# A change to a kernel

A Trainium2 kernel in Tile for eight cores. Each change is traced through the code before it is run; then its result is given, and at the end why.

## The inputs

From the reference program:

~~~python
D_MODEL = 1024
BATCH = 1
SEQ = 512
DEPTH = 1
HEAD_DIM = 64
N_HEADS_FOX = 8
N_HEADS_DSA = 8
N_IDX_HEADS = 8
IDX_DIM = 64
TOPK_MAX = 256
Q_BLOCK = 128
N_BUCKETS = 32
MAX_DISTANCE = 128
D_FF = 2816
EPS = 1e-6
NEG_INF = -1e30
FOX_W = N_HEADS_FOX * HEAD_DIM
DSA_W = N_HEADS_DSA * HEAD_DIM
IDX_Q_W = N_IDX_HEADS * IDX_DIM
IN_SPLITS = (FOX_W, FOX_W, FOX_W, N_HEADS_FOX,
             DSA_W, HEAD_DIM, HEAD_DIM,
             IDX_Q_W, IDX_DIM, N_IDX_HEADS,
             D_MODEL, D_MODEL)
IN_WIDTH = 3 * FOX_W + N_HEADS_FOX + DSA_W + 2 * HEAD_DIM + IDX_Q_W + IDX_DIM + N_IDX_HEADS + 2 * D_MODEL
kernel_name = "hybrid_fox_dsa_macaron_gated"
_drawn_inputs = setup_float32
def setup_float32(seed: int = 0) -> dict:
    key = jax.random.key(0)
    ks = jax.random.split(key, 24)
    f32 = jnp.float32
    def dense(k, fan_in, fan_out):
        return jax.random.normal(k, (fan_in, fan_out), f32) * fan_in ** -0.5
    def gain(k, n):
        return 1.0 + 0.02 * jax.random.normal(k, (n,), f32)
    return {
        "x": jax.random.normal(ks[0], (BATCH, SEQ, D_MODEL), f32),
        "ffn1_norm": gain(ks[1], D_MODEL),
        "ffn1_w_gate": dense(ks[2], D_MODEL, D_FF),
        "ffn1_w_up": dense(ks[3], D_MODEL, D_FF),
        "ffn1_w_down": dense(ks[4], D_FF, D_MODEL),
        "mix_norm": gain(ks[5], D_MODEL),
        "w_in": dense(ks[6], D_MODEL, IN_WIDTH),
        "b_forget": 1.0 + 0.1 * jax.random.normal(ks[7], (N_HEADS_FOX,), f32),
        "fox_q_norm": gain(ks[8], HEAD_DIM),
        "fox_k_norm": gain(ks[9], HEAD_DIM),
        "dsa_q_norm": gain(ks[10], HEAD_DIM),
        "dsa_k_norm": gain(ks[11], HEAD_DIM),
        "rel_bias": 0.5 * jax.random.normal(ks[12], (N_BUCKETS, N_HEADS_DSA), f32),
        "w_branch_a": dense(ks[13], FOX_W, D_MODEL),
        "w_branch_b": dense(ks[14], DSA_W, D_MODEL),
        "w_out": dense(ks[15], D_MODEL, D_MODEL),
        "ffn2_norm": gain(ks[16], D_MODEL),
        "ffn2_w_gate": dense(ks[17], D_MODEL, D_FF),
        "ffn2_w_up": dense(ks[18], D_MODEL, D_FF),
        "ffn2_w_down": dense(ks[19], D_FF, D_MODEL),
    }
def setup_float32(seed=0):
    import zlib
    import numpy as np
    out = dict(_drawn_inputs(seed))
    spreads = {}
    factors = {'ffn1_norm': 4.753,
     'mix_norm': 4.041,
     'b_forget': 4.808,
     'fox_q_norm': 8.0,
     'fox_k_norm': 8.0,
     'dsa_q_norm': 8.0,
     'dsa_k_norm': 8.0,
     'ffn2_norm': 7.522,
     'rel_bias': 3.072}
    for name, (base, spread) in spreads.items():
        noise = np.random.default_rng([zlib.crc32(name.encode()), seed]).standard_normal(out[name].shape)
        drawn = base * np.exp(spread * noise) if base else spread * noise
        out[name] = __import__('jax').numpy.asarray(drawn.astype(out[name].dtype))
    for name, factor in factors.items():
        out[name] = (out[name] * factor).astype(out[name].dtype)
    return out
def setup_inputs():
    return {k: jnp.asarray(v).astype(jnp.bfloat16) for k, v in setup_float32(0).items()}
~~~

## The kernel

This version passes the check below. Parts that the changes do not touch are left out, as marked.

~~~python
import math
from contextlib import ExitStack
import numpy as np
import ml_dtypes
from concourse import mybir
import concourse.bass as bass
dt = mybir.dt
A = mybir.AluOpType
AF = mybir.ActivationFunctionType
X = mybir.AxisListType.X
F32, F16, BF, FR = dt.float32, dt.float16, dt.bfloat16, dt.float32r
GROUPS = [list(range(8))]
AX = ("core_a", "core_b", "hbm")
EPS = 1e-6
WARM = 6
ET = mybir.EngineType
KO = (0, 2, 4, 6, 1, 3, 5, 7)
MT = [(0, 128), (128, 128), (256, 96)]
NEG = -1e30
def input_shard_spec():
    s = {}
    for n in ("ffn1", "ffn2"):
        s[n + "_w_gate"] = (None, AX)
        s[n + "_w_up"] = (None, AX)
        s[n + "_w_down"] = (AX, None)
    return s
def _bucket(rel):
    relf = np.maximum(rel, 1).astype(np.float32)
    large = 16 + (np.log(relf / np.float32(16)) / np.float32(math.log(8.0)) * np.float32(16)).astype(np.int32)
    large = np.minimum(large, 31)
    return np.where(rel < 16, rel, large)
# ... lines 32 to 70 left out
class Arena:
    def __init__(self, pool, limit):
        self.pool, self.limit, self.placed = pool, limit, []
    def __call__(self, name, shape, dtype, s, e):
        n = int(np.prod(shape[1:])) * {F32: 4, FR: 4, F16: 2, BF: 2}[dtype]
        n = (n + 31) // 32 * 32
        busy = sorted((o, o + m) for o, m, a, b in self.placed if not (b < s or e < a))
        off = 0
        for lo, hi in busy:
            if off + n <= lo:
                break
            off = max(off, hi)
        assert off + n <= self.limit, (name, off, n)
        self.placed.append((off, n, s, e))
        return self.pool.tile(list(shape), dtype, name=name, offset=off)
def kernel(tc, ins, outs):
    nc = tc.nc
    with tc.sbuf_pool(name="sb", bufs=1) as sb, tc.psum_pool(name="ps", bufs=1) as pp:
        _body(tc, nc, ins, outs, sb, pp)
def _body(tc, nc, ins, outs, sb, pp):
    V, S, G, T = nc.vector, nc.scalar, nc.gpsimd, nc.tensor
    al = Arena(sb, 206 * 1024)
    seq = [0]
    def bank(i):
        seq[0] += 1
        return pp.tile([128, 512], F32, name=f"bk{seq[0]}", tag=f"b{i}")
    def mm(o, l, r, start, stop):
        T.matmul(o, l, r, start=start, stop=stop, skip_group_check=True)
    d = {k: v[tuple([slice(None)] * len(v.shape))] for k, v in ins.items()}
    c_id, c_oh, c_bf, c_fm, c_im = _consts(nc)
    xr = d["x"][0]
    w_idx = al("w_idx", [128, 8, 712], BF, 0, 4)
    w_mid = al("w_mid", [128, 8, 2056], BF, 0, 4)
    w_gat = [al(f"w_gat{i}", [128, 8, 1024], BF, 2, 4) for i in range(2)]
    idt = al("idt", [128, 128], BF, 0, 9)
# ... lines 106 to 114 left out
    x_sb = [al(f"x_sb{t}", [128, 1024], BF, 0, 0) for t in range(4)]
    wg = al("wg", [128, 8, 352], BF, 0, 0)
    wu = al("wu", [128, 8, 352], BF, 0, 0)
    wd = al("wd", [128, 3, 1024], BF, 0, 1)
# ... lines 119 to 121 left out
    flip = cb[:, 1024:1152]
    identf, onesf, swapf, meanf, two_i = (cf[:, i * 128:(i + 1) * 128] for i in range(5))
    G.memset(onesf, 1.0)
    G.memset(meanf, 1.0 / 1024)
    S.preload_act_table_set("exp_and_others")
    nc.scalar.dma_start(out=idt[:], in_=c_id[:, :])
    ng1 = al("ng1", [8, 128], BF, 0, 0)
    ng2 = al("ng2", [20, 128], BF, 0, 0)
    nc.scalar.dma_start(out=ng1[:], in_=d["ffn1_norm"].rearrange("(k p) -> k p", p=128))
    xv = xr.rearrange("(t p) d -> p t d", p=128)
    for t in range(4):
        nc.sync.dma_start(out=x_sb[t][:], in_=xv[:, t, :])
    nc.sync.dma_start(out=wg[:], in_=d["ffn1_w_gate"].rearrange("(k p) f -> p k f", p=128))
    nc.sync.dma_start(out=wu[:], in_=d["ffn1_w_up"].rearrange("(k p) f -> p k f", p=128))
    bfb = al("bfb", [8, 1], BF, 0, 9)
    rb = al("rb", [64, 8], BF, 0, 0)
    G.memset(rb[:], 1.0)
    for i, n in enumerate(("mix_norm", "ffn2_norm")):
        G.dma_start(out=ng2[i * 8:(i + 1) * 8, :], in_=d[n].rearrange("(k p) -> k p", p=128))
    for i, n in enumerate(("fox_q_norm", "fox_k_norm", "dsa_q_norm", "dsa_k_norm")):
        G.dma_start(out=ng2[16 + i:17 + i, :].rearrange("o (a b) -> o a b", a=2),
                    in_=d[n].unsqueeze(0).unsqueeze(0).to_broadcast([1, 2, 64]))
    G.dma_start(out=bfb[:], in_=d["b_forget"].unsqueeze(1))
    G.dma_start(out=rb[0:32, :], in_=d["rel_bias"])
    pid = nc.sync.partition_id()
    xo = al("xo", [64, 1024], BF, 0, 1)
    nc.sync.dma_start(out=oht[:], in_=c_oh[:, bass.ds(448 - pid * 64, 576)])
    nc.sync.dma_start(out=xo[:], in_=xr[bass.ds(pid * 64, 64), :])
    for mt, (o, m) in enumerate(MT):
        nc.sync.dma_start(out=wd[0:m, mt, :], in_=d["ffn1_w_down"][o:o + m, :])
    wv = d["w_in"].rearrange("(k p) f -> p k f", p=128)
    nc.sync.dma_start(out=cb[:], in_=c_bf[:, :])
    nc.sync.dma_start(out=w_idx[:], in_=wv[:, :, 2056:2768])
    nc.sync.dma_start(out=imask[:], in_=c_im[bass.ds(pid, 1), :, :].rearrange("o p k -> (o p) k"))
    nc.sync.dma_start(out=fmask[:], in_=c_fm[bass.ds(pid, 1), :, :].rearrange("o p k -> (o p) k"))
    wa = al("wa", [128, 4, 1024], BF, 2, 6)
    wb = al("wb", [128, 4, 1024], BF, 2, 6)
    bt0 = al("bt0", [128, 4, 512], BF, 0, 1)
# ... lines 160 to 166 left out
    with tc.manual_schedule(engines={ET.PE}):
# ... lines 168 to 171 left out
        for i in range(9):
            mm(b[:], zw[:, 0:128], zw, True, True)
        wikd = al("wikd", [128, 8, 128], BF, 0, 2)
        wdkd = al("wdkd", [128, 8, 128], BF, 0, 3)
# ... lines 176 to 178 left out
        for hf in range(2):
            G.tensor_copy(wikd[:, :, hf * 64:hf * 64 + 64], w_idx[:, :, 640:704])
            G.tensor_copy(wdkd[:, :, hf * 64:hf * 64 + 64], w_idx[:, :, 0:64])
        V.tensor_copy(identf, ident)
        for h in range(2):
            G.tensor_copy(swapf[:, h * 64:h * 64 + 64], ident[:, 64 - h * 64:128 - h * 64])
        G.tensor_scalar(out=two_i, in0=ident, scalar1=2.0, scalar2=None, op0=A.mult)
        b = bank(7)
        mm(b[:, 0:8], ng1[:], ident[0:8, 0:8], True, True)
        V.tensor_copy(gcol[:, 0:8], b[:, 0:8])
        hi = [al(f"hi{k}", [128, 512], FR, 0, 0) for k in range(8)]
# ... lines 190 to 198 left out
        def sumsq(t):
            V.tensor_tensor_reduce(out=sq_j2[:], in0=x_sb[t][:], in1=x_sb[t][:], scale=1.0, scalar=0.0, op0=A.mult, op1=A.add,
                                   accum_out=ss[:, t:t + 1])
# ... lines 202 to 205 left out
        for i in range(4):
            seq[0] += 1
            pts.append(pp.tile([128, 1024], BF, name=f"pt{i}", tag=f"b{3 + i}"))
# ... lines 209 to 221 left out
        V.tensor_scalar(out=ms4, in0=ss, scalar1=1.0 / 1024, scalar2=EPS, op0=A.mult, op1=A.add)
        G.tensor_tensor(out=rs4, in0=ms4, in1=mhalf, op=A.pow)
# ... lines 224 to 259 left out
        def ep1(mt, m, pg, pu):
            i = mt % 2
            g, t_, c = tg[i][0:m, :], tt[i][0:m, :], tcn[i][0:m, :]
            V.tensor_tensor(out=g, in0=pg[0:m, :], in1=R1f[0:m, :], op=A.mult)
            tanhs.append(S.activation(out=t_, in_=g, func=AF.Tanh, scale=0.5))
            V.tensor_tensor(out=c, in0=pu[0:m, :], in1=R1f[0:m, :], op=A.mult)
            V.tensor_tensor(out=c, in0=c, in1=g, op=A.mult)
            V.scalar_tensor_tensor(out=ah[mt][0:m, :], in0=t_, scalar=1.0, in1=c, op0=A.add, op1=A.mult)
        gb = [[bank(i) for i in ((0, 1), (2, 7))[mt]] for mt in range(2)]
        def part(mts, w):
            for k in KO:
                for mt in mts:
                    o, m = MT[mt]
                    mm(gb[mt][w][0:m, :], wr[w][:, k, o:o + m], hi[k][:], k == KO[0], k == KO[7])
# ... lines 274 to 285 left out
    tscr = nc.dram_tensor("tscr", [8, 576], BF)
    with tc.manual_schedule(engines={ET.SP}):
        nc.sync.dma_start(out=tscr[:, :], in_=tsb[:])
        nc.sync.dma_start(out=w_mid[:, :, 512:1024], in_=wv[:, :, 512:1024])
        for h in range(8):
            src = tscr[h:h + 1, 0:512]
            src = bass.AP(src.tensor, src.offset, [[1, 64], [1, 512]])
            nc.sync.dma_start(out=bt0[(h % 2) * 64:(h % 2) * 64 + 64, h // 2, :], in_=src)
        nc.sync.dma_start(out=w_mid[:, :, 1536:2056], in_=wv[:, :, 1536:2056])
    qbdF = al("qbdF", [128, 4, 128], F16, 1, 5)
    qbdD = al("qbdD", [128, 4, 128], F16, 1, 5)
    G.memset(qbdF[:], 0.0)
    G.memset(qbdD[:], 0.0)
    Q = [al(f"Q{i}", [128, 8, 128 if i < 3 else 64], F32, 0, 1) for i in range(5)]
    IKA = al("IKA", [128, 8, 128], F16, 0, 4)
    KA = al("KA", [128, 8, 320], F16, 0, 5)
    VA = al("VA", [128, 4, 576], F16, 0, 5)
    CUM = al("CUM", [40, 8, 64], BF, 0, 5)
    P = [al(f"P{i}", [128, 8, 128 if i < 3 else 64], F32, 1, 1) for i in range(5)]
    x1T = al("x1T", [128, 8, 64], F32, 1, 6)
    xg = al("xg", [128, 8, 64], F32, 1, 2)
    xh = al("xh", [128, 8, 64], F16, 1, 4)
    xl = al("xl", [128, 8, 64], F16, 1, 2)
    sq = al("sq", [128, 8, 64], F32, 1, 2)
    with tc.collective(replica_groups=GROUPS, shared_outs=[t[:] for t in Q] + [IKA[:], KA[:], VA[:], CUM[:]], sems=9) as cc:
        def xch(i, o, src, **kw):
            n = cc.remote_dma_broadcast_einops(o, src, remote_sem=cc.sems[i], **kw)
            cc.wait_inc(cc.sems[i], n, acquire=[o])
        def fin(ct, b):
            n = ct // 2 if ct < 6 else ct - 3
            o = P[n][:].rearrange("p s (c t) -> p s c t", c=2)[:, :, ct % 2, :] if ct < 6 else P[n][:]
            (V.tensor_copy if ct % 2 else S.copy)(o, b[:].rearrange("p (s t) -> p s t", s=8))
            if ct % 2 or ct == 6:
                xch(n, Q[n][:], P[n][:], rearrange="R p S f -> S p R f")
        def down(ct, b, mts):
            for mt in mts:
                m = MT[mt][1]
                mm(b[:], wdr[0:m, mt, ct * 128:(ct + 1) * 128], ah[mt][0:m, :], mt == 0, mt == 2)
        with tc.manual_schedule(engines={ET.PE}):
            bs = [bank(i) for i in (0, 1, 2, 7, 5, 6, 3, 4)]
            for ct in range(6):
# ... lines 327 to 337 left out
        def late(after, *loads):
            for t, _, _ in loads:
                G.tensor_copy(t, after)
            for _, o, i in loads:
                nc.sync.dma_start(out=o, in_=i)
        wo_v = d["w_out"].rearrange("(k p) f -> p k f", p=128)
        def late_v():
            S.copy(w_gat[0][0:1, 0, 512:513], vx[0:1, 0:1])
            loads = [(w_gat[0][:, :, 512:1024], wv[:, :, 3280:3792]),
                     (w_gat[1][:], wv[:, :, 3792:4816]), (wo[:], wo_v),
                     (wb[:], d["w_branch_b"].rearrange("(k p) f -> p k f", p=128)),
                     (wg2[:], d["ffn2_w_gate"].rearrange("(k p) f -> p k f", p=128)),
                     (wu2[:], d["ffn2_w_up"].rearrange("(k p) f -> p k f", p=128))]
            for o, i in loads:
                nc.sync.dma_start(out=o, in_=i)
        def middle():
            bI, bM, bK = bank(0), bank(4), bank(1)
            for t in (w_mid[0:1, 0, 0:1], wa[0:1, 0, 0:1]):
                V.tensor_copy(t, P[4][0:1, 0, 0:1])
            nc.sync.dma_start(out=w_mid[:, :, 0:512], in_=wv[:, :, 0:512])
            nc.sync.dma_start(out=wa[:], in_=d["w_branch_a"].rearrange("(k p) f -> p k f", p=128))
            CH = ((0, 2), (2, 4), (4, 6), (6, 7), (7, 8))
            fl = lambda t, ch: t[:, CH[ch][0]:CH[ch][1], :].rearrange("p c t -> p (c t)")
            def red(ch):
                V.tensor_reduce(out=fl(xg, ch), in_=Q[ch][:].rearrange("p r f -> p f r"), axis=X, op=A.add)
            def resid(ch, src=None):
                V.scalar_tensor_tensor(out=fl(x1T, ch), in0=fl(xg, ch) if src is None else src, scalar=0.25, in1=fl(xoT, ch),
                                       op0=A.mult, op1=A.add)
            def gain(ch):
                cs = slice(*CH[ch])
                V.tensor_tensor(out=xg[:, cs, :], in0=x1T[:, cs, :],
                                in1=gcol[:, 8:16][:, cs].unsqueeze(2).to_broadcast([128, CH[ch][1] - CH[ch][0], 64]), op=A.mult)
            def high(ch, eng):
                (V.tensor_copy if eng is V else S.copy)(fl(xh, ch), fl(xg, ch))
            def low(ch):
                V.tensor_tensor(out=fl(xl, ch), in0=fl(xg, ch), in1=fl(xh, ch), op=A.subtract)
            def square(ch):
                S.activation(out=fl(sq, ch), in_=fl(x1T, ch), func=AF.Square)
            def keys(ch):
                ks = range(*CH[ch])
                for pi, h in enumerate((xh, xl)):
                    for k in ks:
                        mm(bK[:, 0:64], wikd[:, k, :], h[:, k, :], k == first and pi == 0, k == 7 and pi == 1)
                    if pi == 0:
                        for k in ks:
                            mm(bM[:, 0:64], meanf, sq[:, k, :], k == first, k == 7)
            def queries(ch):
                ks = range(*CH[ch])
                for pi, h in enumerate((xh, xl)):
                    for k in ks:
                        for j in range(4):
                            mm(bI[:, j * 64:(j + 1) * 64], w_idx[:, k, 128 + j * 128:256 + j * 128], h[:, k, :],
                               k == first and pi == 0 and j == 0, k == 7 and pi == 1)
                        mm(bI[:, 320:384], wiwd[:, k, :], h[:, k, :], False, k == 7 and pi == 1)
            first = 2
            for j in range(4):
                b = bank((2, 7, 5, 6)[j])
                mm(b[:], flip, bt0[:, j, :], True, True)
                S.copy(btile[:, j, :], b[:])
            bR = bank(3)
            for r in range(8):
                mm(bR[:, 0:128], identf, Q[0][:, r, :], r == 0, r == 7)
            red(1)
            resid(1)
            gain(1)
            high(1, S)
            square(1)
            resid(0, bR[:, 0:128])
            gain(0)
            high(0, S)
            square(0)
            low(1)
            red(2)
            low(0)
            resid(2)
            gain(2)
            high(2, S)
            square(2)
            red(3)
            low(2)
            resid(3)
            gain(3)
            high(3, S)
            square(3)
            red(4)
            low(3)
            resid(4)
            square(4)
            gain(4)
            high(4, V)
            low(4)
            keys(1)
            queries(1)
            keys(0)
            queries(0)
            keys(2)
            keys(3)
            keys(4)
            queries(2)
            queries(3)
            queries(4)
            S.activation(out=lnr[:], in_=bM[:, 0:64], func=AF.Ln, bias=epsc)
            S.activation(out=R1[:], in_=lnr[:], func=AF.Exp, scale=-0.5)
            V.tensor_scalar(out=epr[:], in0=bM[:, 0:64], scalar1=EPS, scalar2=8 * EPS, op0=A.add, op1=A.mult)
            V.tensor_tensor(out=ikf[:], in0=bK[:, 0:64], in1=R1[:], op=A.mult)
            V.tensor_copy(ikx[:, 0:64], ikf[:])
            V.tensor_tensor(out=ikx[:, 64:128], in0=ikf[:], in1=ikx[:, 0:64], op=A.subtract)
            xch(5, IKA[:], ikx[:], repeat="R p f -> S p R f")
            V.tensor_copy(w_mid[0:1, 0, 1024:1025], ikx[0:1, 64:65])
            V.tensor_copy(w_gat[0][0:1, 0, 0:1], ikx[0:1, 64:65])
            nc.sync.dma_start(out=w_mid[:, :, 1024:1536], in_=wv[:, :, 1024:1536])
            nc.sync.dma_start(out=w_gat[0][:, :, 0:512], in_=wv[:, :, 2768:3280])
            S.copy(iqh[:], bI[:, 0:256])
            V.tensor_copy(iwr[:], bI[0:8, 320:384].unsqueeze(1).to_broadcast([8, 2, 64]))
            V.tensor_tensor(out=iql[:], in0=bI[:, 0:256], in1=iqh[:], op=A.subtract)
            bW, bKK, bQ, bV = bank(6), bank(2), bank(5), bank(3)
            for k in range(8):
                mm(bW[0:8, 64:128], w_mid[:, k, 1536:1544], xh[:, k, :], k == 0, k == 7)
            for k in range(8):
                mm(bKK[:, 256:320], wdkd[:, k, :], xh[:, k, :], k == 0, k == 7)
            mm(bW[:, 448:456], iwr[:].rearrange("p a t -> p (a t)"), identf[0:8, 0:8], True, True)
            mm(bW[0:64, 200:201], R1[0:1, :], onesf[0:1, 0:1], True, True)
            for j in range(4):
                for k in range(8):
                    mm(bKK[:, j * 64:(j + 1) * 64], w_mid[:, k, 512 + j * 128:640 + j * 128], xh[:, k, :], k == 0, k == 7)
            V.tensor_copy(bfc, bfb[:])
            V.tensor_tensor(out=zf[:], in0=bW[0:8, 64:128], in1=R1[0:8, :], op=A.mult)
            V.tensor_copy(wq[:], bW[:, 448:456])
            V.tensor_copy(R1c, bW[0:64, 200:201])
            V.tensor_scalar(out=zf[:], in0=zf[:], scalar1=bfc, scalar2=None, op0=A.add)
            V.scalar_tensor_tensor(out=za[:], in0=zf[:], scalar=-1.0, in1=zf[:], op0=A.mult, op1=A.max)
            S.activation(out=za[:], in_=za[:], func=AF.Exp, scale=-1.0)
            S.activation(out=za[:], in_=za[:], func=AF.Ln, bias=1.0)
            V.tensor_scalar(out=ghalf, in0=gcol[:, 16:24], scalar1=0.5, scalar2=None, op0=A.mult)
            V.scalar_tensor_tensor(out=lf[:], in0=zf[:], scalar=0.0, in1=za[:], op0=A.min, op1=A.subtract)
            V.tensor_tensor_scan(out=lcl[:], data0=onesf[0:8, 0:64], data1=lf[:], initial=0.0, op0=A.mult, op1=A.subtract)
            V.tensor_copy(cl[0:8, :], lcl[:])
            V.tensor_tensor(out=cl[32:40, :], in0=lcl[:], in1=cl[0:8, :], op=A.subtract)
            xch(8, CUM[:], cl[:], repeat="R p f -> S p R f")
            S.activation(out=dsq[:], in_=bKK[:, 0:320], func=AF.Square)
            V.tensor_tensor(out=xn[:], in0=xh[:], in1=R1[:].unsqueeze(1).to_broadcast([128, 8, 64]), op=A.mult)
            ikv = IKA[:].rearrange("p (a b) f -> p a b f", b=2)
            for g in range(2):
                bb = (bank(6), bank(7)) if g == 0 else (bank(0), bank(1))
                for jj in range(2):
                    j = 2 * g + jj
                    for pi, (qq, c) in enumerate(((iqh, 0), (iql, 0), (iqh, 1))):
                        for s in range(2):
                            for r in range(2):
                                rr = slice(r * 64, r * 64 + 64)
                                mm(bb[r][s * 64:s * 64 + 64, jj * 256:jj * 256 + 256].rearrange("p (a t) -> p a t", a=4),
                                   qq[rr, j * 64:(j + 1) * 64], ikv[rr, :, s, c * 64:(c + 1) * 64], pi == 0, pi == 2)
                for r in range(2):
                    S.activation(out=rl[2 * g + r][:], in_=bb[r][:], func=AF.Relu)
            b7k = bank(4)
            e8 = lambda n: epr[:].unsqueeze(1).to_broadcast([128, n, 64])
            mm(b7k[:, 0:320].rearrange("p (a t) -> p a t", t=64), ones_b, e8(5), True, False)
            mm(b7k[:, 0:320], blk, dsq[:], False, True)
            S.activation(out=rd[:], in_=b7k[:, 0:320], func=AF.Ln)
            S.activation(out=rd[:], in_=rd[:], func=AF.Exp, scale=-0.5)
            heads = [(g, r, jj) for g in range(2) for jj in range(2) for r in range(2)]
            for n, (g, r, jj) in enumerate(heads):
                h = 2 * (2 * g + jj) + r
                src = rl[2 * g + r][:, jj * 256:jj * 256 + 256]
                w = wq[:, h:h + 1]
                if n == 1:
                    V.tensor_scalar(out=wk[:], in0=src, scalar1=w, scalar2=None, op0=A.mult)
                else:
                    o = (acc, wk)[n % 2]
                    V.scalar_tensor_tensor(out=o[:], in0=src, scalar=w, in1=imask[:] if n == 0 else o[:],
                                           op0=A.mult, op1=A.add)
                if n == 6:
                    V.tensor_tensor(out=kx[:], in0=bKK[:, 0:320], in1=rd[:], op=A.mult)
                    xch(6, KA[:], kx[:], repeat="R p f -> S p R f")
            V.tensor_tensor(out=acc[:], in0=acc[:], in1=wk[:], op=A.add)
            def topk(r):
                src = acc if r == 0 else wk
                V.max(srt[:, r * 8:r * 8 + 8], src[:])
                if r < 15:
                    V.match_replace(out=wk[:], in_to_replace=srt[:, r * 8:r * 8 + 8], in_values=src[:], imm_value=-3e38)
            for k in range(8):
                mm(bV[0:64, :], xh[:, k, :], w_mid[:, k, 1024:1536], k == 0, k == 7)
            bDv = bank(4)
            for k in range(8):
                mm(bDv[0:64, 128:192], xh[:, k, :], w_idx[:, k, 64:128], k == 0, k == 7)
            S.activation(out=vx[:, 0:512], in_=bV[0:64, :], func=AF.Copy, scale=R1c)
            S.activation(out=vx[:, 512:576], in_=bDv[0:64, 128:192], func=AF.Copy, scale=R1c)
            late_v()
            xch(7, VA[:], vx[:], repeat="R (s i) f -> S (R i) s f", sizes=dict(s=4))
            for c0, w0 in ((0, 0), (256, 1544)):
                for j in range(4):
                    for k in range(8):
                        mm(bQ[:, c0 + j * 64:c0 + j * 64 + 64], w_mid[:, k, w0 + j * 128:w0 + j * 128 + 128], xh[:, k, :], k == 0, k == 7)
            S.activation(out=qsq[:], in_=bQ[:], func=AF.Square)
            b7q = bank(6)
            mm(b7q[:].rearrange("p (a t) -> p a t", t=64), ones_b, e8(8), True, False)
            mm(b7q[:], blk, qsq[:], False, True)
            for gi in range(2):
                c = slice(gi * 256, gi * 256 + 256)
                S.activation(out=tq[:, c], in_=bQ[:, c], func=AF.Copy, scale=qkg[:, gi:gi + 1])
            S.activation(out=rq[:], in_=b7q[:], func=AF.Ln)
            S.activation(out=rq[:], in_=rq[:], func=AF.Exp, scale=-0.5)
            S.preload_act_table_set("exp_and_others")
            topk(0)
            topk(1)
            V.tensor_tensor_scan(out=off[:, 1:9], data0=onesf[0:40, 0:8], data1=CUM[:, :, 63], initial=0.0, op0=A.mult, op1=A.add)
            V.tensor_copy(offb[0:40, :], off[:, 0:8])
            V.tensor_tensor(out=offb[64:104, :], in0=off[:, 0:8], in1=offb[0:40, :], op=A.subtract)
            def gate(i, b, cts):
                for ct in cts:
                    for k in range(8):
                        mm(b[:, ct * 64:(ct + 1) * 64], w_gat[i][:, k, ct * 128:(ct + 1) * 128], xn[:, k, :], k == 0, k == 7)
            def gate_tanh(i, b):
                S.activation(out=eg[i][:], in_=b[:], func=AF.Tanh, scale=0.5)
            st = {}
            SB = (7, 0, 4, 5, 7, 0, 4, 5)
            TB = (6, 3, 6, 3, 7, 0, 4, 5)
            def cums(n):
                b = st[n] = bank(SB[n])
                mm(b[:], sel[0:40, n * 128:(n + 1) * 128], CUM[:].rearrange("p r t -> p (r t)"), True, False)
                mm(b[:].rearrange("p (r t) -> p r t", r=8), sel[0:104, n * 128:(n + 1) * 128],
                   offb[:].unsqueeze(2).to_broadcast([104, 8, 64]), False, False)
            def scores(n):
                kd, j = n // 4, n % 4
                if kd:
                    st[n] = bank(SB[n])
                qb = qbdF if kd == 0 else qbdD
                kk = KA[:, :, j * 64:(j + 1) * 64] if kd == 0 else KA[:, :, 256:320]
                mm(st[n][:].rearrange("p (r t) -> p r t", r=8), qb[:, j, :], kk, kd == 1, kd == 0)
            def choose(n):
                for s, dp in enumerate((dup0, dup1)):
                    mm(st[n][:].rearrange("p (a b t) -> p a b t", b=2, t=64)[:, :, s, :], dp,
                       msel[:].rearrange("p (a t) -> p a t", a=4), False, s == 1)
            def top(n):
                kd, j, i = n // 4, n % 4, n % 4
                V.tensor_tensor_reduce(out=L[i][:], in0=st[n][:], in1=fmask[:] if kd == 0 else btile[:, j, :], scale=-1.0,
                                       scalar=3e38, op0=A.add, op1=A.min, accum_out=stt[:, n, 0:1])
                S.activation(out=Pm[i][:].rearrange("p (s r i) -> p r s i", s=4, r=8),
                             in_=L[i][:].rearrange("p (r s i) -> p r s i", s=4, r=8), func=AF.Exp,
                             scale=-1.0, bias=stt[:, n, 0:1], accum_out=stt[:, n, 1:2])
            def diag(n, eng):
                V.reciprocal(out=stt[:, n, 1:2], in_=stt[:, n, 1:2])
                eng.tensor_scalar(out=dgs[n % 4][:], in0=identf, scalar1=stt[:, n, 1:2], scalar2=None, op0=A.mult)
            def trans(n):
                i = n % 4
                b = st[n, "t"] = bank(TB[n])
                for s in range(4):
                    mm(b[:, s * 128:(s + 1) * 128], Pm[i][:, s * 128:(s + 1) * 128], dgs[i][:], True, True)
            def ptev(n, eng):
                (V.tensor_copy if eng is V else S.copy)(PT[n % 4][:], st[n, "t"][:])
            def pvm(n, bo):
                kd, j, i = n // 4, n % 4, n % 4
                for hf in range(2):
                    c0 = (2 * j + hf) * 64 if kd == 0 else 512
                    for s in range(4):
                        mm(bo[hf * 64:hf * 64 + 64, j * 64:(j + 1) * 64], VA[:, s, c0:c0 + 64],
                           PT[i][:, s * 128 + hf * 64:s * 128 + hf * 64 + 64], s == 0, s == 3)
            def branch(i, b, w, cts):
                for ct in cts:
                    for k in range(4):
                        mm(b[:, ct * 64:(ct + 1) * 64], w[:, k, ct * 128:(ct + 1) * 128], oTs[i][:, k * 64:(k + 1) * 64], k == 0, k == 3)
            def qput(gi, o):
                for hf in range(2):
                    h = slice(hf * 64, hf * 64 + 64)
                    c = slice(gi * 256, gi * 256 + 256)
                    V.tensor_tensor(out=o[h, :, hf * 64:hf * 64 + 64], in0=tq[h, c].rearrange("p (a t) -> p a t", t=64),
                                    in1=rq[h, c].rearrange("p (a t) -> p a t", t=64), op=A.mult)
            for n in range(4):
                cums(n)
            topk(2)
            topk(3)
            topk(4)
            qput(0, qbdF)
            for n in range(4):
                scores(n)
            topk(5)
            qput(1, qbdD)
            bg = bank(1)
            gate(0, bg, range(0, 4))
            top(0)
            topk(6)
            top(1)
            diag(0, G)
            topk(7)
            top(2)
            diag(1, G)
            bo = bank(2)
            trans(0)
            ptev(0, S)
            gate(0, bg, range(4, 6))
            topk(8)
            top(3)
            diag(2, G)
            trans(1)
            ptev(1, S)
            pvm(0, bo)
            gate(0, bg, range(6, 8))
            topk(9)
            diag(3, G)
            trans(2)
            ptev(2, S)
            pvm(1, bo)
            gate_tanh(0, bg)
            trans(3)
            ptev(3, S)
            pvm(2, bo)
            pvm(3, bo)
            S.copy(oTs[0][:], bo[:, 0:256])
            for n in range(4, 8):
                scores(n)
            bg = bank(6)
            gate(1, bg, range(0, 4))
            b = bank(3)
            branch(0, b, wa, range(8))
            S.copy(brs[:], b[:])
            G.tensor_tensor(out=eg[0][:], in0=eg[0][:], in1=brs[:], op=A.mult)
            G.tensor_tensor(out=mg[0][:].rearrange("p a t -> p (a t)"), in0=eg[0][:], in1=brs[:], op=A.add)
            for r in range(10, 16):
                topk(r)
            bS = bank(1)
            mm(bS[:, 0:128], swapf, srt[:], True, True)
            V.tensor_tensor(out=mrg[:], in0=srt[:], in1=bS[:, 127::-1], op=A.max)
            V.tensor_reduce(out=thr, in_=mrg[:], axis=X, op=A.min)
            V.tensor_scalar(out=msel[:], in0=acc[:], scalar1=thr, scalar2=NEG, op0=A.is_lt, op1=A.mult)
            for n in range(4, 8):
                choose(n)
            bO[:] = [bank(1), bank(2)]
            for hf in range(2):
                mm(bO[hf][:, 0:256], two_i, x1T[:, 4 * hf:4 * hf + 4, :].rearrange("p a t -> p (a t)"), True, False)
            bo = bank(3)
            def recip(n):
                V.reciprocal(out=stt[:, n, 1:2], in_=stt[:, n, 1:2])
            def dscale(n):
                V.tensor_scalar(out=dgs[n % 4][:], in0=identf, scalar1=stt[:, n, 1:2], scalar2=None, op0=A.mult)
            top(4)
            top(5)
            top(6)
            recip(4)
            top(7)
            dscale(4)
            recip(5)
            recip(6)
            dscale(5)
            dscale(6)
            recip(7)
            trans(4)
            gate(1, bg, range(4, 6))
            dscale(7)
            trans(5)
            gate(1, bg, range(6, 8))
            ptev(4, V)
            ptev(5, S)
            trans(6)
            ptev(6, S)
            trans(7)
            ptev(7, V)
            gate_tanh(1, bg)
            pvm(5, bo)
            pvm(4, bo)
            pvm(6, bo)
            pvm(7, bo)
            S.copy(oTs[1][:], bo[:, 0:256])
            S.preload_act_table_set("natural_log_exp_and_others")
            b = bank(7)
            for hf in range(2):
                branch(1, b, wb, range(4 * hf, 4 * hf + 4))
                c = slice(hf * 256, hf * 256 + 256)
                m0, m1 = (t[:].rearrange("p a t -> p (a t)")[:, c] for t in mg)
                V.scalar_tensor_tensor(out=eg[1][:, c], in0=eg[1][:, c], scalar=1.0, in1=b[:, c], op0=A.add, op1=A.mult)
                V.tensor_tensor(out=m1, in0=eg[1][:, c], in1=m0, op=A.add)
                b = bank(0)
        bO = []
        def out_proj(i, hf, ks):
            for c in range(4):
                ct = 4 * hf + c
                for k in ks:
                    mm(bO[hf][:, c * 64:(c + 1) * 64], wo[:, k, ct * 128:(ct + 1) * 128], mg[i][:, k, :], False, k == 7)
        lnr = al("lnr", [128, 64], F32, 2, 2)
        R1 = al("R1", [128, 64], F32, 2, 5)
        epr = al("epr", [128, 64], BF, 2, 3)
        ikf = al("ikf", [128, 64], F32, 2, 2)
# ... lines 719 to 721 left out
        iwr = al("iwr", [8, 2, 64], F32, 2, 4)
        wq = al("wq", [128, 8], F32, 2, 4)
        xn = al("xn", [128, 8, 64], F16, 2, 5)
        zf = al("zf", [8, 64], F32, 3, 3)
        za = al("za", [8, 64], F32, 3, 3)
        lf = al("lf", [8, 64], F32, 3, 4)
        bfc = small[0:8, 21:22]
        R1c = small[0:64, 20:21]
        thr = small[:, 22:23]
        ghalf = small[:, 24:32]
        acc = al("acc", [128, 256], F32, 3, 4)
        wk = al("wk", [128, 256], F32, 3, 4)
        srt = al("srt", [128, 128], F32, 3, 4)
        mrg = al("mrg", [128, 128], F32, 3, 4)
        msel = al("msel", [128, 256], BF, 3, 5)
        rl = [al(f"rl{i}", [128, 512], F32, 3, 4) for i in range(4)]
        tq, brs = rl[0], rl[1]
        qsq = al("qsq", [128, 512], BF, 3, 3)
        dsq = al("dsq", [128, 320], BF, 3, 3)
        kx = al("kx", [128, 320], F16, 3, 4)
        vx = al("vx", [64, 576], F16, 3, 4)
        rq = al("rq", [128, 512], F32, 3, 4)
        rd = al("rd", [128, 320], F32, 3, 5)
        lcl = al("lcl", [8, 64], F32, 3, 4)
        eg = [al(f"eg{i}", [128, 512], F32, 3, 6) for i in range(2)]
        mg = [al(f"mg{i}", [128, 8, 64], F16, 4, 6) for i in range(2)]
        L = [al(f"L{i}", [128, 512], F32, 4, 5) for i in range(4)]
        Pm = [al(f"Pm{i}", [128, 512], F16, 4, 5) for i in range(4)]
        PT = [al(f"PT{i}", [128, 512], F16, 4, 5) for i in range(4)]
# ... lines 751 to 757 left out
    HA = [al(f"HA{i}", [128, 8, 256], F16, 5, 7) for i in range(2)]
# ... lines 759 to 761 left out
    OU = [al(f"OU{i}", [128, 8, 128], BF, 5, 8) for i in range(4)]
# ... lines 763 to 767 left out
    with tc.collective(replica_groups=GROUPS, shared_outs=[t[:] for t in HA + [R2A, X2N] + Q2 + OU], sems=12) as cc:
        def xch(i, o, src, **kw):
            n = cc.remote_dma_broadcast_einops(o, src, remote_sem=cc.sems[i], **kw)
            cc.wait_inc(cc.sems[i], n, acquire=[o])
# ... lines 772 to 776 left out
        for hf in range(2):
# ... lines 778 to 792 left out
        S.activation(out=R2o[:], in_=b[:, 0:64], func=AF.Ln, bias=epsc)
# ... lines 794 to 797 left out
        for hf in range(2):
# ... lines 799 to 811 left out
        def ep2(mt, m, pg, pu):
            i = mt % 2
            g, t_, c = ug[i][0:m, :], ut[i][0:m, :], uc[i][0:m, :]
            V.tensor_tensor(out=g, in0=pg[0:m, :], in1=R2f[0:m, :], op=A.mult)
            S.activation(out=t_, in_=g, func=AF.Tanh, scale=0.5)
            V.tensor_tensor(out=c, in0=pu[0:m, :], in1=g, op=A.mult)
            V.scalar_tensor_tensor(out=a2[mt][0:m, :], in0=t_, scalar=1.0, in1=c, op0=A.add, op1=A.mult)
        gu = {mt: [bank(i) for i in ((0, 1), (2, 7), (3, 4))[mt]] for mt in range(3)}
        rtok = small[:, 48:52]
        def gu_mm(mt, ks, inner):
            o, m = MT[mt]
            order = [(k, w) for k in ks for w in range(2)] if inner else [(k, w) for w in range(2) for k in ks]
            for k, w in order:
                mm(gu[mt][w][0:m, :], (wg2, wu2)[w][:, k, o:o + m], hv[k // 4][:, k % 4], k == 0, k == 7)
# ... lines 826 to 840 left out
        def down2(s, mts):
            if s not in banks:
                p = ((5, 6), (0, 1), (2, 7), (3, 4))[s]
                banks[s] = (bank(p[0]), bank(p[1]))
            for mt in mts:
                m = MT[mt][1]
                lh = a2[mt][0:m, s * 128:(s + 1) * 128]
                for hf in range(2):
                    mm(banks[s][hf][:], lh, wd2[0:m, mt, hf * 512:(hf + 1) * 512], mt == 0, mt == 2)
        def send(s):
            V.tensor_scalar(out=P2[s][:, 0:512], in0=banks[s][0][:], scalar1=rtok[:, s:s + 1], scalar2=None, op0=A.mult)
            S.activation(out=P2[s][:, 512:1024], in_=banks[s][1][:], func=AF.Copy, scale=rtok[:, s:s + 1])
            xch(3 + s, Q2[s][:], P2[s][:].rearrange("p (S c) -> p S c", S=8), rearrange="R p S c -> S p R c")
        def total(s):
            b = bank(5 + s % 2)
            mm(b[:, 0:128], ident, X2N[:, s, :], True, False)
            for r in range(8):
                mm(b[:, 0:128], ident, Q2[s][:, r, :], False, r == 7)
            S.activation(out=os_[s][:], in_=b[:, 0:128], func=AF.Copy, scale=0.25)
            xch(7 + s, OU[s][:], os_[s][:], repeat="R p c -> S p R c")
            nc.sync.dma_start(out=outs[0][0].rearrange("(r s i) d -> r s i d", r=8, s=4)[:, s, :, :],
                              in_=OU[s][:].rearrange("p r c -> p (r c)"))
# ... lines 863 to 874 left out
~~~

## The check

Each version is built for the chip and then run in the instruction-level simulator with its race detector on. The run must end, and the outputs must be finite and agree with the reference within bounds. A version can fail by a data race, a semaphore race, a deadlock, NaN or inf, wrong values, a read of memory that it has not written, or a refusal by the build. The simulator fills memory that was never written with NaN and refuses most reads of bytes that still belong to an earlier tile. Tile gives a tile its slot at its first write; tiles of one tag take their slots in the order in which the code first writes them, while other ready work may be reordered; a deadlock over slots is found when the kernel is built.

## Change 1, to the kernel above

~~~diff
--- before.py
+++ after.py
@@ -131,7 +131,9 @@
     xv = xr.rearrange("(t p) d -> p t d", p=128)
     for t in range(4):
         nc.sync.dma_start(out=x_sb[t][:], in_=xv[:, t, :])
-    nc.sync.dma_start(out=wg[:], in_=d["ffn1_w_gate"].rearrange("(k p) f -> p k f", p=128))
+    for i in range(2):
+        nc.sync.dma_start(out=wg[:].rearrange("p (k two) f -> p two k f", two=2)[:, i],
+                          in_=d["ffn1_w_gate"].rearrange("(k two p) f -> p two k f", two=2, p=128)[:, i])
     nc.sync.dma_start(out=wu[:], in_=d["ffn1_w_up"].rearrange("(k p) f -> p k f", p=128))
     bfb = al("bfb", [8, 1], BF, 0, 9)
     rb = al("rb", [64, 8], BF, 0, 0)
@@ -308,8 +310,10 @@
     xl = al("xl", [128, 8, 64], F16, 1, 2)
     sq = al("sq", [128, 8, 64], F32, 1, 2)
     with tc.collective(replica_groups=GROUPS, shared_outs=[t[:] for t in Q] + [IKA[:], KA[:], VA[:], CUM[:]], sems=9) as cc:
+        sent = {}
         def xch(i, o, src, **kw):
             n = cc.remote_dma_broadcast_einops(o, src, remote_sem=cc.sems[i], **kw)
+            sent[i] = next(x for x in reversed(nc.cur_bb.bb.instructions) if "RemoteDMABroadcast" in type(x).__name__)
             cc.wait_inc(cc.sems[i], n, acquire=[o])
         def fin(ct, b):
             n = ct // 2 if ct < 6 else ct - 3
@@ -369,8 +373,9 @@
                                 in1=gcol[:, 8:16][:, cs].unsqueeze(2).to_broadcast([128, CH[ch][1] - CH[ch][0], 64]), op=A.mult)
             def high(ch, eng):
                 (V.tensor_copy if eng is V else S.copy)(fl(xh, ch), fl(xg, ch))
-            def low(ch):
-                V.tensor_tensor(out=fl(xl, ch), in0=fl(xg, ch), in1=fl(xh, ch), op=A.subtract)
+            def low(ch, eng=G):
+                with tc.issue_after(sent[4]):
+                    eng.tensor_tensor(out=fl(xl, ch), in0=fl(xg, ch), in1=fl(xh, ch), op=A.subtract)
             def square(ch):
                 S.activation(out=fl(sq, ch), in_=fl(x1T, ch), func=AF.Square)
             def keys(ch):
@@ -397,6 +402,9 @@
             bR = bank(3)
             for r in range(8):
                 mm(bR[:, 0:128], identf, Q[0][:, r, :], r == 0, r == 7)
+            bR2 = bank(2)
+            for r in range(8):
+                mm(bR2[:, 0:128], identf, Q[2][:, r, :], r == 0, r == 7)
             red(1)
             resid(1)
             gain(1)
@@ -407,30 +415,29 @@
             high(0, S)
             square(0)
             low(1)
-            red(2)
-            low(0)
-            resid(2)
+            resid(2, bR2[:, 0:128])
             gain(2)
             high(2, S)
             square(2)
+            low(0)
             red(3)
-            low(2)
             resid(3)
             gain(3)
             high(3, S)
             square(3)
+            low(2)
             red(4)
             low(3)
             resid(4)
             square(4)
             gain(4)
             high(4, V)
-            low(4)
+            low(4, V)
             keys(1)
             queries(1)
             keys(0)
+            keys(2)
             queries(0)
-            keys(2)
             keys(3)
             keys(4)
             queries(2)
@@ -455,15 +462,14 @@
                 mm(bW[0:8, 64:128], w_mid[:, k, 1536:1544], xh[:, k, :], k == 0, k == 7)
             for k in range(8):
                 mm(bKK[:, 256:320], wdkd[:, k, :], xh[:, k, :], k == 0, k == 7)
+            def foxkeys(js):
+                for j in js:
+                    for k in range(8):
+                        mm(bKK[:, j * 64:(j + 1) * 64], w_mid[:, k, 512 + j * 128:640 + j * 128], xh[:, k, :], k == 0, k == 7)
             mm(bW[:, 448:456], iwr[:].rearrange("p a t -> p (a t)"), identf[0:8, 0:8], True, True)
             mm(bW[0:64, 200:201], R1[0:1, :], onesf[0:1, 0:1], True, True)
-            for j in range(4):
-                for k in range(8):
-                    mm(bKK[:, j * 64:(j + 1) * 64], w_mid[:, k, 512 + j * 128:640 + j * 128], xh[:, k, :], k == 0, k == 7)
             V.tensor_copy(bfc, bfb[:])
             V.tensor_tensor(out=zf[:], in0=bW[0:8, 64:128], in1=R1[0:8, :], op=A.mult)
-            V.tensor_copy(wq[:], bW[:, 448:456])
-            V.tensor_copy(R1c, bW[0:64, 200:201])
             V.tensor_scalar(out=zf[:], in0=zf[:], scalar1=bfc, scalar2=None, op0=A.add)
             V.scalar_tensor_tensor(out=za[:], in0=zf[:], scalar=-1.0, in1=zf[:], op0=A.mult, op1=A.max)
             S.activation(out=za[:], in_=za[:], func=AF.Exp, scale=-1.0)
@@ -474,11 +480,13 @@
             V.tensor_copy(cl[0:8, :], lcl[:])
             V.tensor_tensor(out=cl[32:40, :], in0=lcl[:], in1=cl[0:8, :], op=A.subtract)
             xch(8, CUM[:], cl[:], repeat="R p f -> S p R f")
-            S.activation(out=dsq[:], in_=bKK[:, 0:320], func=AF.Square)
-            V.tensor_tensor(out=xn[:], in0=xh[:], in1=R1[:].unsqueeze(1).to_broadcast([128, 8, 64]), op=A.mult)
+            V.tensor_copy(wq[:], bW[:, 448:456])
+            V.tensor_copy(R1c, bW[0:64, 200:201])
+            with tc.issue_after(sent[5]):
+                G.tensor_tensor(out=xn[:], in0=xh[:], in1=R1[:].unsqueeze(1).to_broadcast([128, 8, 64]), op=A.mult)
             ikv = IKA[:].rearrange("p (a b) f -> p a b f", b=2)
             for g in range(2):
-                bb = (bank(6), bank(7)) if g == 0 else (bank(0), bank(1))
+                bb = (bank(7), bank(3)) if g == 0 else (bank(1), bank(4))
                 for jj in range(2):
                     j = 2 * g + jj
                     for pi, (qq, c) in enumerate(((iqh, 0), (iql, 0), (iqh, 1))):
@@ -489,7 +497,9 @@
                                    qq[rr, j * 64:(j + 1) * 64], ikv[rr, :, s, c * 64:(c + 1) * 64], pi == 0, pi == 2)
                 for r in range(2):
                     S.activation(out=rl[2 * g + r][:], in_=bb[r][:], func=AF.Relu)
-            b7k = bank(4)
+            foxkeys(range(4))
+            S.activation(out=dsq[:], in_=bKK[:, 0:320], func=AF.Square)
+            b7k = bank(0)
             e8 = lambda n: epr[:].unsqueeze(1).to_broadcast([128, n, 64])
             mm(b7k[:, 0:320].rearrange("p (a t) -> p a t", t=64), ones_b, e8(5), True, False)
             mm(b7k[:, 0:320], blk, dsq[:], False, True)
@@ -506,15 +516,15 @@
                     o = (acc, wk)[n % 2]
                     V.scalar_tensor_tensor(out=o[:], in0=src, scalar=w, in1=imask[:] if n == 0 else o[:],
                                            op0=A.mult, op1=A.add)
-                if n == 6:
-                    V.tensor_tensor(out=kx[:], in0=bKK[:, 0:320], in1=rd[:], op=A.mult)
-                    xch(6, KA[:], kx[:], repeat="R p f -> S p R f")
             V.tensor_tensor(out=acc[:], in0=acc[:], in1=wk[:], op=A.add)
             def topk(r):
                 src = acc if r == 0 else wk
                 V.max(srt[:, r * 8:r * 8 + 8], src[:])
                 if r < 15:
                     V.match_replace(out=wk[:], in_to_replace=srt[:, r * 8:r * 8 + 8], in_values=src[:], imm_value=-3e38)
+            topk(0)
+            V.tensor_tensor(out=kx[:], in0=bKK[:, 0:320], in1=rd[:], op=A.mult)
+            xch(6, KA[:], kx[:], repeat="R p f -> S p R f")
             for k in range(8):
                 mm(bV[0:64, :], xh[:, k, :], w_mid[:, k, 1024:1536], k == 0, k == 7)
             bDv = bank(4)
@@ -538,7 +548,6 @@
             S.activation(out=rq[:], in_=b7q[:], func=AF.Ln)
             S.activation(out=rq[:], in_=rq[:], func=AF.Exp, scale=-0.5)
             S.preload_act_table_set("exp_and_others")
-            topk(0)
             topk(1)
             V.tensor_tensor_scan(out=off[:, 1:9], data0=onesf[0:40, 0:8], data1=CUM[:, :, 63], initial=0.0, op0=A.mult, op1=A.add)
             V.tensor_copy(offb[0:40, :], off[:, 0:8])
@@ -600,18 +609,19 @@
                 for hf in range(2):
                     h = slice(hf * 64, hf * 64 + 64)
                     c = slice(gi * 256, gi * 256 + 256)
-                    V.tensor_tensor(out=o[h, :, hf * 64:hf * 64 + 64], in0=tq[h, c].rearrange("p (a t) -> p a t", t=64),
-                                    in1=rq[h, c].rearrange("p (a t) -> p a t", t=64), op=A.mult)
+                    with tc.issue_after(sent[7]):
+                        G.tensor_tensor(out=o[h, :, hf * 64:hf * 64 + 64], in0=tq[h, c].rearrange("p (a t) -> p a t", t=64),
+                                        in1=rq[h, c].rearrange("p (a t) -> p a t", t=64), op=A.mult)
+            qput(0, qbdF)
+            qput(1, qbdD)
             for n in range(4):
                 cums(n)
             topk(2)
             topk(3)
             topk(4)
-            qput(0, qbdF)
             for n in range(4):
                 scores(n)
             topk(5)
-            qput(1, qbdD)
             bg = bank(1)
             gate(0, bg, range(0, 4))
             top(0)
@@ -647,24 +657,22 @@
                 scores(n)
             bg = bank(6)
             gate(1, bg, range(0, 4))
-            b = bank(3)
-            branch(0, b, wa, range(8))
-            S.copy(brs[:], b[:])
-            G.tensor_tensor(out=eg[0][:], in0=eg[0][:], in1=brs[:], op=A.mult)
-            G.tensor_tensor(out=mg[0][:].rearrange("p a t -> p (a t)"), in0=eg[0][:], in1=brs[:], op=A.add)
             for r in range(10, 16):
                 topk(r)
             bS = bank(1)
-            mm(bS[:, 0:128], swapf, srt[:], True, True)
+            mm(bS[:, 0:120], swapf, srt[:, 0:120], True, True)
+            mm(bS[:, 120:128], swapf, srt[:, 120:128], True, True)
             V.tensor_tensor(out=mrg[:], in0=srt[:], in1=bS[:, 127::-1], op=A.max)
             V.tensor_reduce(out=thr, in_=mrg[:], axis=X, op=A.min)
             V.tensor_scalar(out=msel[:], in0=acc[:], scalar1=thr, scalar2=NEG, op0=A.is_lt, op1=A.mult)
             for n in range(4, 8):
                 choose(n)
+            b = bank(3)
+            branch(0, b, wa, range(8))
             bO[:] = [bank(1), bank(2)]
             for hf in range(2):
                 mm(bO[hf][:, 0:256], two_i, x1T[:, 4 * hf:4 * hf + 4, :].rearrange("p a t -> p (a t)"), True, False)
-            bo = bank(3)
+            bo = bank(1)
             def recip(n):
                 V.reciprocal(out=stt[:, n, 1:2], in_=stt[:, n, 1:2])
             def dscale(n):
@@ -681,6 +689,9 @@
             dscale(6)
             recip(7)
             trans(4)
+            S.copy(brs[:], b[:])
+            G.tensor_tensor(out=eg[0][:], in0=eg[0][:], in1=brs[:], op=A.mult)
+            G.tensor_tensor(out=mg[0][:].rearrange("p a t -> p (a t)"), in0=eg[0][:], in1=brs[:], op=A.add)
             gate(1, bg, range(4, 6))
             dscale(7)
             trans(5)
~~~

### Trace

1. The hunks, in order.
- `wg` load: one DMA becomes two, over even and odd k.
- `xch` in the first collective: records `sent[i]`, the last instruction whose class name contains "RemoteDMABroadcast".
- `low`: moves from V to G by default, inside `tc.issue_after(sent[4])`.
- `bR2 = bank(2)`: the sum of `Q[2]` is now made on PE.
- Reordering of `red/resid/low` and `keys/queries`: touches `xg, xl, x1T, bK, bM, bI`.
- `foxkeys`: the `bKK[:, 0:256]` matmuls move behind the index scores.
- `wq`, `R1c` copies move behind `xch(8)`; `xn` goes to G.
- Score banks become (7, 3) and (1, 4); `b7k` becomes bank 0.
- `kx` and `xch(6)` move behind `topk(0)`.
- `qput` goes to G and earlier.
- `branch(0)` with `b = bank(3)` moves behind `choose`; its `brs`/`eg`/`mg` consumers move behind `trans(4)`.
- The `swapf` matmul splits 120 + 8 columns.
- The second `bo` goes from bank 3 to bank 1.

2. `wg` halves. For i = 0 the destination blocks are k = 0, 2, 4, 6 and for i = 1 they are 1, 3, 5, 7. The source split `(k two p)` with two=2, p=128 takes the same blocks of 128 rows. All eight blocks are written once, and each side's partitions are the leading dim. Coverage is complete.

3. Does every `sent` key exist at its use? `fin` gives ct=1→0, 3→1, 5→2, 6→3, 7→4, so `sent[4]` exists once the down projections are traced, if `middle` follows them. The call of `middle` is left out, but the old body already reads Q. `sent[5]` is set by `xch(5, IKA...)` before `xn`; `sent[7]` by `xch(7, VA...)` before `qput`. What the builder lists in `nc.cur_bb.bb.instructions` is not printed; no fault follows from that.

4. Operands moved to G. `low` uses `xg, xh, xl`; `xn` uses `xh, R1`; `qput` uses `tq, rq, qbd*`. All are `al(...)` tiles in SBUF. The Trainium skill forbids GpSimd any PSUM operand, and none of these is in PSUM. `low(4, V)` remains on V with SBUF operands too.

5. `bR2`. Bank 2 was last the flip tile of j=0, released by `S.copy(btile[:, 0, :], b[:])`. The eight matmuls run with start at r=0 and stop at r=7; `resid(2, bR2[:, 0:128])` matches CH[2] = (4, 6), which is 2×64 columns. The next b2 tile, `bKK`, is written after `resid(2)` feeds `xh`. No cycle: `resid(2)` needs only `bR2` and `xoT`. `red(2)` wrote `xg` before; now `gain(2)` writes it, from `x1T`, before any read.

6. Key and query order. `keys(1)` starts `bK` and `bM` at k = first = 2; `keys(0)`, `keys(2)` accumulate; `keys(4)` ends at k=7. `queries(1)` starts `bI` at j=0, and the other columns find their bits clear and overwrite. Moving `keys(2)` ahead of `queries(0)` crosses no bank. `low(2)` still precedes `keys(2)`.

7. Score banks, by first write.
- b7: flip tile j=1, then `bb` g=0, later `cums(0)`.
- b3: `bR`, then `bb[1]` of g=0, then `bV`. `bV` is declared earlier but written after; the slot is taken at first write, so `bb` precedes it and is released by its Relu.
- b1: `bK`, then `bb[0]` of g=1, then `bg`.
- b4: `bM`, then `bb[1]` of g=1, then `bDv`.
- b0: `bI`, then `b7k`; `iqh`, `iwr`, `iql` read `bI` before.
- b6: `bW` is read by the moved `wq` and `R1c` copies, before `b7q`.
None of these waits runs backward.

8. `foxkeys`. `bKK[:, 256:320]` is finished first; a later start clears bits of the bank but not data, as the Trainium skill states for `first_mm`, and each 64-column group completes before the next. `dsq` and `kx` read after `foxkeys(range(4))`. `kx` needs `rd`, made after `b7k`, before its new place.

9. Split of `bS`. The two matmuls cover columns 0–119 and 120–127, each start and stop; the second clears bits only. `bS[:, 127::-1]` finds all 128 columns.

10. Bank 3 at `branch(0)`. `trans(3)` holds b3 (TB[3] = 3), released by `ptev(3, S)`; `b = bank(3)` then is read by `S.copy(brs[:], b[:])`. No later tile in `middle` needs b3. `brs` is read by G before `mg[0]`. This closes, and leaves the question of who now receives `bo`.

11. Bank 1 in the last part. The changed lines give:
`bO[:] = [bank(1), bank(2)]`
`mm(bO[hf][:, 0:256], two_i, x1T..., True, False)`
`bo = bank(1)`
The pool has `bufs=1` and `bank` uses `tag=f"b{i}"`, so tag b1 has one slot. Tiles of b1 are first written in code order: `bS`, `bO[0]` (by the `two_i` matmul), then `bo` (by `pvm(5, bo)`). May `bO[0]` be released before `pvm(5)`? Its seeding matmul has stop False, and `out_proj` has `mm(bO[hf][:, ...], wo..., mg[i][:, k, :], False, k == 7)`, accumulating onto the same tile. No rebinding of `bO` to another bank is printed; the callers of `out_proj` lie in left-out lines of the second collective.

12. Following the wait around. `bo` needs the slot of `bO[0]`, hence the end of every access to `bO[0]`. The `out_proj(1, 0, ...)` matmuls read `mg[1]`. `mg[1]` comes from `V.tensor_tensor(out=m1, in0=eg[1][:, c], in1=m0, ...)`, whose `eg[1]` comes from `branch(1, b, wb, ...)`, which reads `oTs[1]`. `oTs[1]` is written by `S.copy(oTs[1][:], bo[:, 0:256])`, and that reads `bo`, filled by `pvm(5)`, `pvm(4)`, `pvm(6)`, `pvm(7)`. So `pvm(5)` waits for `out_proj(1, 0)`, which waits for `pvm`. The previous version had `bo = bank(3)`, whose predecessor `branch(0)` was already read by `S.copy(brs...)`, so the cycle is new.

13. Could `pvm` be served first? The `two_i` matmul precedes it in code, and tiles of one tag are first written in that order. With a single slot no other choice exists. The only escape would be that mg[1] is never projected through `bO[0]`; with `wo` columns split by hf, half of the output would then lack its branch. The printed `out_proj` is written for both i and hf.

14. Weighing. The DMA split, the G moves and the other bank swaps close on their lines. The second `bo` on b1 makes a slot cycle that does not depend on the schedule, and it is found when the kernel is built, before any value or race matters. The forecast is a deadlock over the bank 1 slot.

Verdict before the run: it deadlocks (chance of passing: 4 in 100).

### Result

The version deadlocked.

~~~text
concourse.bass_interp.DeadlockException: Deadlock detected!
Tile bk65_1264 (needed by I-1341, InstMatmult from kernel.py::98) is waiting for a slot of tag 'b1' of pool 'ps' (bufs=1); all of that tag's slots are held by bk63_1260.
If the tiles on a line above must be live at the same time, raise bufs= for their tag or give some of them another tag.
Core 0, ins I-1342, InstMatmult from kernel.py::98 deadlocked waiting for instruction I-1341, InstMatmult from kernel.py::98 to start in instruction I-1342
Core 0, ins I-1343, InstMatmult from kernel.py::98 deadlocked waiting for instruction I-1342, InstMatmult from kernel.py::98 to start in instruction I-1343
Core 0, ins I-1348, InstMatmult from kernel.py::98 deadlocked waiting for instruction I-1347, InstMatmult from concourse/kernels/
~~~

## Trying a fix

Steps 11 and 12 found this fault: bk65 is `bo = bank(1)`, its first matmul is I-1341 in `pvm(5, bo)`, and bk63 is `bO[0]`, two `bank` calls earlier. The repair needs a bank whose tile is released without `bo`; bank 3's is, by `S.copy(brs[:], b[:])`.

~~~diff
--- before.py
+++ after.py
@@ -673,5 +673,5 @@
             for hf in range(2):
                 mm(bO[hf][:, 0:256], two_i, x1T[:, 4 * hf:4 * hf + 4, :].rearrange("p a t -> p (a t)"), True, False)
-            bo = bank(1)
+            bo = bank(3)
             def recip(n):
                 V.reciprocal(out=stt[:, n, 1:2], in_=stt[:, n, 1:2])
~~~

Bank 3 now goes `trans(3)`, `branch(0)`, `bo`. The brs copy needs only `branch(0)` and comes before `pvm(5)` in code, so the wait ends. Banks 4, 5, 7 and 0 serve the transposes, and `bO` keeps 1 and 2, as in the passing version. The remaining risk is a second fault hidden by the deadlock, in the moved Pool work, the `sent` edges or the halved `wg` load; the printed lines show none. Chance of passing: 89 in 100.

The patched version passed the check.

The run confirms that the deadlock is gone and that no second fault hid behind it in the check; the patched version was not run on a chip. The patch cures the fault by taking back one line. It puts the slot of `bo` behind `S.copy(brs[:], b[:])`. "The brs copy needs only `branch(0)`" is too narrow: `brs` is `rl[1]`, so the copy also waits for that tile's earlier score readers. No hunk was tested alone.

## Why change 1 failed

A one-slot tag can pass to its next tile only if the present tile's last access does not depend on that next tile. The rule comes from `bufs=1` and `tag=f"b{i}"`, and from the slot being given at the first write. Before the change the two tiles that must live together, `bO[0]` and the second `bo`, had different tags, `b1` and `b3`.

On a chip. The build stops while the instructions are being ordered, so no program exists and nothing reaches a chip.

The trace in hindsight. The forecast was right, and steps 11 and 12 decided it.

The use of `bO` in the second collective lies in left-out lines, so steps 11 to 13 rested on the printed body of `out_proj`; the message confirms that the slot was not released. Step 3 left open what the builder lists as instructions; the build got as far as the slots, and the patched version keeps those lines and passes, which settles it for the check. Steps 7 and 10 on the other banks agree with the patched version: it keeps those bank assignments, and adds `bo` to bank 3 after the `branch(0)` tile. No second fault was named, and none showed.

To carry over. When a change moves a PSUM tile to another bank tag with one slot, list the tiles of that tag in order of first write and check that the holder's last reader or accumulating matmul does not depend on the new tile.
